# A change to a kernel

A Trainium2 kernel in Tile for eight cores. Each change is traced through the code before it is run; then its result is given, and at the end why.

## The inputs

From the reference program:

~~~python
D_MODEL = 1024
BATCH = 1
SEQ = 1024
DEPTH = 1
HEAD_DIM = 64
MIX_WIDTH = D_MODEL
RWKV_WIDTH = 3 * D_MODEL // 8
LRU_WIDTH = D_MODEL // 4
SBA_WIDTH = MIX_WIDTH - RWKV_WIDTH - LRU_WIDTH
RWKV_HEADS = RWKV_WIDTH // HEAD_DIM
LRU_BLOCKS = LRU_WIDTH // HEAD_DIM
SBA_HEADS = SBA_WIDTH // HEAD_DIM
DECAY_RANK = 64
ICLR_RANK = 64
GATE_RANK = 128
RWKV_GN_EPS = 64e-5
CONV_WIDTH = 4
LRU_C = 8.0
SBA_BLOCK = 128
RWKV_COLS = 3 * RWKV_WIDTH + DECAY_RANK + ICLR_RANK + GATE_RANK
LRU_COLS = 2 * LRU_WIDTH
SBA_COLS = 3 * SBA_WIDTH
IN_COLS = RWKV_COLS + LRU_COLS + SBA_COLS
N_EXPERTS = 16
N_GROUPS = 4
EXPERTS_PER_GROUP = N_EXPERTS // N_GROUPS
TOP_K = 2
D_EXPERT = 512
MOE_BLOCK = 256
ALPHA = (2.0 * DEPTH) ** 0.25
BETA = (8.0 * DEPTH) ** -0.25
LN_EPS = 1e-5
RMS_EPS = 1e-6
kernel_name = 'hymba_rwkv7_rglru_stickbreak_grouped_moe'
~~~

The reference program's inputs, by name, type and shape, before any split over the cores:

~~~text
x: bfloat16 [1, 1024, 1024]
w_in: bfloat16 [1, 1024, 3072]
shift_mu: bfloat16 [1, 1408]
rwkv_w0: bfloat16 [1, 384]
rwkv_w_up: bfloat16 [1, 64, 384]
rwkv_a0: bfloat16 [1, 384]
rwkv_a_up: bfloat16 [1, 64, 384]
rwkv_g_up: bfloat16 [1, 128, 384]
rwkv_k_k: bfloat16 [1, 384]
rwkv_k_a: bfloat16 [1, 384]
rwkv_r_k: bfloat16 [1, 384]
rwkv_ln_g: bfloat16 [1, 384]
rwkv_ln_b: bfloat16 [1, 384]
lru_conv_w: bfloat16 [1, 4, 256]
lru_conv_b: bfloat16 [1, 256]
lru_wa: bfloat16 [1, 4, 64, 64]
lru_ba: bfloat16 [1, 256]
lru_wx: bfloat16 [1, 4, 64, 64]
lru_bx: bfloat16 [1, 256]
lru_lambda: bfloat16 [1, 256]
lru_norm_g: bfloat16 [1, 256]
sba_norm_g: bfloat16 [1, 384]
w_out: bfloat16 [1, 1024, 1024]
ln1_g: bfloat16 [1, 1024]
ln1_b: bfloat16 [1, 1024]
ln2_g: bfloat16 [1, 1024]
ln2_b: bfloat16 [1, 1024]
router_w: bfloat16 [1024, 16]
router_b: bfloat16 [16]
exp_w_gate: bfloat16 [1, 16, 1024, 512]
exp_w_up: bfloat16 [1, 16, 1024, 512]
exp_w_down: bfloat16 [1, 16, 512, 1024]
~~~

## The kernel

This version passes the check below.

~~~python
from contextlib import ExitStack
from concourse import mybir
import concourse.bass as bass
AF = mybir.ActivationFunctionType
OP = mybir.AluOpType
AX = mybir.AxisListType
BF = mybir.dt.bfloat16
F32 = mybir.dt.float32
I32 = mybir.dt.int32
FH = mybir.dt.float16
FR = mybir.dt.float32r
ALPHA = 2.0 ** 0.25
GRP = [list(range(8))]
CDEC = 0.6065306597126334
TAP = None
CAP = 192
SIG, LNE = "sigmoid_and_others", "natural_log_exp_and_others"
def input_shard_spec():
    e = ("core_a", "core_b", "hbm")
    return {
        "exp_w_gate": (None, e, None, None),
        "exp_w_up": (None, e, None, None),
        "exp_w_down": (None, e, None, None),
    }
def kernel(tc, ins, outs):
    with ExitStack() as es:
        _body(tc, ins, outs, es)
def _body(tc, ins, outs, es):
    nc = tc.nc
    out = outs[0]
    S, G = nc.scalar, nc.gpsimd
    class Ord:
        def __init__(self, eng, on):
            self.eng, self.on = eng, on
        def __getattr__(self, n):
            f = getattr(self.eng, n)
            def g(*a, **k):
                i = f(*a, **k)
                return tc.keep_in_program_order(i) if self.on else i
            return g
    T, V = Ord(nc.tensor, True), Ord(nc.vector, False)
    def tap(name, ap):
        if TAP is not None:
            TAP(tc, name, ap)
    wp_es, wk_es = ExitStack(), ExitStack()
    cst = es.enter_context(tc.sbuf_pool(name="cst", bufs=1))
    wk = wk_es.enter_context(tc.sbuf_pool(name="wk", bufs=1))
    wp = wp_es.enter_context(tc.sbuf_pool(name="wp", bufs=1, side="right"))
    ps_es = ExitStack()
    ps = ps_es.enter_context(tc.psum_pool(name="ps", bufs=1))
    def C(shape, dt, name):
        return cst.tile(shape, dt, name=name)
    def W(shape, dt, name):
        return wk.tile(shape, dt, name=name)
    def PS(shape=None, dt=F32, tag="g"):
        return ps.tile(shape or [128, 512], dt, name=tag, tag=tag, bufs={"g": 5, "z": 2, "t": 1}[tag])
    def bc(ap, shape, axis):
        return ap.unsqueeze(axis).to_broadcast(shape)
    NOSYNC = mybir.DependencyInfo(mybir.DependencyClass.NoSync, mybir.DependencyReason.DATA)
    phs = {"cur": [], "pre": None}
    def after(b, a):
        tc.add_manual_dep(b.ins, a.ins.name, NOSYNC, reason="order")
    def phase(setname):
        pre = S.preload_act_table_set(setname)
        for a in phs["cur"]:
            after(pre, a)
        phs["cur"], phs["pre"] = [], pre
    def ACT(*a, **k):
        r = S.activation(*a, **k)
        if phs["pre"] is not None:
            after(r, phs["pre"])
        phs["cur"].append(r)
        return r
    tij = C([128, 128], F32, "tij")
    tc.keep_in_program_order(
        G.iota(tij[:], pattern=[[1, 128]], base=0, channel_multiplier=-1, allow_small_or_imprecise_dtypes=True))
    sh = [128, 3, 128]
    w_in = wp.tile([128, 8, 3072], BF, name="w_in")
    wsrc = ins["w_in"][0].rearrange("(k p) c -> p k c", p=128)
    def load_w(eng, c0, c1):
        return eng.dma_start(out=w_in[:, :, c0:c1], in_=wsrc[:, :, c0:c1])
    wa_up = W([128, 384], BF, "wa_up")
    g_up = W([128, 384], BF, "g_up")
    pv1 = wp.tile([34, 128], BF, name="pv1")
    pv2 = wp.tile([14, 128], BF, name="pv2")
    pv3 = wp.tile([5, 128], BF, name="pv3")
    rows = {}
    r0 = 0
    psrc = {}
    for j, grp in enumerate([[
        ("mu", ins["shift_mu"][0], 11), ("w0", ins["rwkv_w0"][0], 3), ("a0", ins["rwkv_a0"][0], 3),
        ("k_k", ins["rwkv_k_k"][0], 3), ("k_a", ins["rwkv_k_a"][0], 3), ("r_k", ins["rwkv_r_k"][0], 3),
        ("ln_g", ins["rwkv_ln_g"][0], 3), ("ln_b", ins["rwkv_ln_b"][0], 3),
        ("lam", ins["lru_lambda"][0], 2)], [
        ("cw", ins["lru_conv_w"][0].flatten(), 8), ("cb", ins["lru_conv_b"][0], 2),
        ("ba", ins["lru_ba"][0], 2), ("bx", ins["lru_bx"][0], 2)], [
        ("lng", ins["lru_norm_g"][0], 2), ("sng", ins["sba_norm_g"][0], 3)]]):
        r0 = 0
        for n, src, nr in grp:
            rows[n] = (j, r0, nr)
            psrc[n] = src
            r0 += nr
    def load_p(eng, n):
        j, a, k = rows[n]
        eng.dma_start(out=(pv1, pv2, pv3)[j][a:a + k, :], in_=psrc[n].rearrange("(r p) -> r p", p=128))
    nc.scalar.dma_start(out=wa_up[0:64, :], in_=ins["rwkv_w_up"][0])
    nc.scalar.dma_start(out=wa_up[64:128, :], in_=ins["rwkv_a_up"][0])
    load_w(nc.scalar, 1152, 1408)
    nc.scalar.dma_start(out=g_up[:], in_=ins["rwkv_g_up"][0])
    pid_s = nc.sync.partition_id()
    x_own = C([128, 1024], BF, "x_own")
    nc.sync.dma_start(out=x_own[:], in_=ins["x"][0, bass.ds(pid_s * 128, 128), :])
    x_halo = wp.tile([4, 1024], BF, name="x_halo")
    nc.sync.dma_start(out=x_halo[:], in_=ins["x"][0, bass.ds((pid_s * 128 + 1020) % 1024, 4), :])
    for n in ("mu", "k_k", "k_a", "r_k"):
        load_p(nc.gpsimd, n)
    for n in ("w0", "a0", "lam", "ln_g", "ln_b"):
        load_p(nc.sync, n)
    lw2 = W([128, 2, 2, 128], BF, "lw2")
    V.memset(lw2[:], 0.0)
    for q, nm in enumerate(["lru_wa", "lru_wx"]):
        for u in range(2):
            hb = 64 * u
            nc.gpsimd.dma_start(out=lw2[hb:hb + 64, q, :, hb:hb + 64],
                                in_=ins[nm][0].rearrange("(i u) a b -> u a i b", u=2)[u])
    for cc_ in [(1664, 1920), "cw", "cb", "ba", "bx", (1408, 1664), (384, 768), (2304, 2688), (2688, 3072),
                "lng", "sng", (0, 384), (768, 1152), (1920, 2304)]:
        if isinstance(cc_, str):
            load_p(nc.sync, cc_)
        else:
            load_w(nc.sync, *cc_)
    ident = C([128, 128], BF, "ident")
    V.tensor_scalar(ident[:], tij[:], 0.0, None, OP.is_equal)
    identh = C([128, 128], FH, "identh")
    V.tensor_scalar(identh[:], tij[:], 0.0, None, OP.is_equal)
    identf = C([128, 128], F32, "identf")
    V.tensor_scalar(identf[:], tij[:], 0.0, None, OP.is_equal)
    mask4 = C([128, 4, 128], BF, "mask4")
    for q in range(4):
        V.tensor_scalar(mask4[:, q, :], tij[:], 0.0, None, OP.is_ge if q % 2 else OP.is_gt)
    ti = wp.tile([128, 128], I32, name="ti", tag="ti")
    ji = wp.tile([128, 128], I32, name="ji")
    G.iota(ti[:], pattern=[[0, 128]], base=0, channel_multiplier=1)
    G.iota(ji[:], pattern=[[1, 128]], base=0, channel_multiplier=0)
    xo = wp.tile([128, 128], I32, name="xo")
    V.tensor_tensor(xo[:], ti[:], ji[:], OP.bitwise_xor)
    xs = wp.tile([128, 128], F32, name="xs", tag="ti")
    V.tensor_copy(xs[:], xo[:])
    V.scalar_tensor_tensor(xs[:], tij[:], 0.0, xs[:], OP.is_lt, OP.mult)
    ge = wp.tile([128, 8, 128], BF, name="ge")
    for l in range(8):
        V.tensor_scalar(ge[:, l, :], xs[:], float(2 ** l), None, OP.is_ge)
    lm = C([128, 7, 128], BF, "lm")
    V.tensor_tensor(lm[:], ge[:, 0:7, :], ge[:, 1:8, :], OP.subtract)
    bones = C([128, 128], BF, "bones")
    bonesf = wp.tile([128, 128], F32, name="bonesf")
    for t_ in (bones, bonesf):
        V.memset(t_[:], 0.0)
        V.memset(t_[0:64, 0:64], 1.0)
        V.memset(t_[64:128, 64:128], 1.0)
    cenf = wp.tile([128, 128], F32, name="cenf")
    V.scalar_tensor_tensor(cenf[:], bonesf[:], -1.0 / 64, identf[:], OP.mult, OP.add)
    bonesr = C([128, 128], FR, "bonesr")
    V.tensor_copy(bonesr[:], bonesf[:])
    cenr = C([128, 128], FR, "cenr")
    V.tensor_copy(cenr[:], cenf[:])
    id64 = C([128, 64], F32, "id64")
    V.tensor_add(id64[:], identf[:, 0:64], identf[:, 64:128])
    rst = wp.tile(sh, BF, name="rst")
    V.memset(rst[:], 1.0)
    V.memset(rst[:, :, 0:1], 0.0)
    ctab = C([128, 8], F32, "ctab")
    ktab = C([128, 5], F32, "ktab")
    G.iota(ktab[:], pattern=[[CAP, 5]], base=CAP, channel_multiplier=0, allow_small_or_imprecise_dtypes=True)
    G.iota(ctab[:], pattern=[[128, 8]], base=0, channel_multiplier=0, allow_small_or_imprecise_dtypes=True)
    pid_v = nc.vector.partition_id()
    thr = C([128, 1], F32, "thr")
    V.tensor_copy(thr[:], ctab[:, bass.ds(pid_v, 1)])
    hm = C([128, 1], F32, "hm")
    V.tensor_scalar(hm[:], thr[:], 0.0, None, OP.is_gt)
    def const(v, name):
        t = C([128, 1], F32, name)
        V.memset(t[:], v)
        return t
    ep6, ep4, ep5, l10 = const(1e-6, "ep6"), const(64e-5, "ep4"), const(1e-5, "ep5"), const(6.931471805599453, "l10")
    ones = C([128, 128], BF, "ones")
    V.memset(ones[:], 1.0)
    iotaC = C([128, CAP], BF, "iotaC")
    G.iota(iotaC[:], pattern=[[1, CAP]], base=0, channel_multiplier=0, allow_small_or_imprecise_dtypes=True)
    tri4 = C([128, 4, 4], F32, "tri4")
    V.memset(tri4[:], 0.0)
    for i in range(1, 4):
        V.memset(tri4[:, i, 0:i], 1.0)
    zer = C([128, 128], F32, "zer")
    V.memset(zer[:], 0.0)
    SA = W([128, 8, 3, 64], FH, "SA")
    V.memset(SA[:, 0], 0.0)
    e1 = W([128, 3, 129], F32, "e1")
    V.memset(e1[:, :, 0:1], 1.0)
    carr = W([128, 2, 9], F32, "carr")
    V.memset(carr[:], 0.0)
    xT = W([128, 8, 132], BF, "xT")
    pt = PS([128, 8, 128], BF)
    for k in range(8):
        T.transpose(pt[:, k, :], x_own[:, k * 128:(k + 1) * 128], ident[:])
    V.tensor_copy(xT[:, :, 4:132], pt[:])
    ph = PS([128, 8, 4], BF)
    for k in range(8):
        T.transpose(ph[:, k, :], x_halo[:, k * 128:(k + 1) * 128], ident[0:4, 0:4])
    V.tensor_scalar(xT[:, :, 0:4], ph[:], hm[:], None, OP.mult)
    pvT_ps = PS([128, 34], BF)
    T.transpose(pvT_ps[:], pv1[:], ident[0:34, 0:34])
    pvT = C([128, 34], F32, "pvT")
    pvT2 = C([128, 14], F32, "pvT2")
    pvT3 = C([128, 5], F32, "pvT3")
    V.tensor_copy(pvT[:], pvT_ps[:])
    def prm(n, i=None):
        j, a, k = rows[n]
        t_ = (pvT, pvT2, pvT3)[j]
        return t_[:, a:a + k] if i is None else t_[:, a + i:a + i + 1]
    omu = C([128, 11], F32, "omu")
    V.tensor_scalar(omu[:], prm("mu"), -1.0, 1.0, OP.mult, OP.add)
    oka = C([128, 3], F32, "oka")
    V.tensor_scalar(oka[:], prm("k_a"), -1.0, 1.0, OP.mult, OP.add)
    phase(LNE)
    c8 = C([128, 2], F32, "c8")
    lt0 = C([128, 2], F32, "lt0")
    lt1 = C([128, 2], F32, "lt1")
    S.activation(lt0[:], prm("lam"), AF.Abs)
    ACT(lt0[:], lt0[:], AF.Exp, scale=-1.0)
    ACT(lt0[:], lt0[:], AF.Ln, bias=1.0)
    V.tensor_scalar(lt1[:], prm("lam"), -1.0, 0.0, OP.mult, OP.max)
    V.tensor_add(lt0[:], lt0[:], lt1[:])
    V.tensor_scalar(c8[:], lt0[:], 8.0, None, OP.mult)
    phase(SIG)
    smask = W([128, 1024], BF, "smask")
    for c in range(2):
        sidx = wp.tile([128, 512], F32, name="sidx")
        G.iota(sidx[:], pattern=[[1, 512]], base=512 * c, channel_multiplier=-1, allow_small_or_imprecise_dtypes=True)
        V.tensor_scalar(smask[:, c * 512:(c + 1) * 512], sidx[:], thr[:], -1e30, OP.is_ge, OP.mult)
    def proj(c0, dst, lo):
        for k in range(8):
            T.matmul(dst, lhsT=w_in[:, k, c0:c0 + 128], rhs=xT[:, k, lo:132], start=(k == 0), stop=(k == 7))
    def shifted(c0, m, dst):
        p = PS([128, 132])
        proj(c0, p[:], 0)
        tmp = wk.tile([128, 128], F32, name="shtmp", bufs=3)
        S.activation(tmp[:], p[:, 4:132], AF.Copy, scale=omu[:, m:m + 1])
        V.scalar_tensor_tensor(dst, p[:, 3:131], prm("mu", m), tmp[:], OP.mult, OP.add)
    def t3(name, dt=F32):
        return wk.tile(sh, dt, name=name, tag="t3", bufs=6)
    dwa = W([128, 128], F32, "dwa")
    shifted(1152, 9, dwa[:])
    dgr = W([128, 128], F32, "dgr")
    shifted(1280, 10, dgr[:])
    dwb = W([128, 128], FH, "dwb")
    ACT(dwb[0:64, :], dwa[0:64, :], AF.Tanh)
    V.tensor_copy(dwb[64:128, :], dwa[64:128, :])
    dgb = W([128, 128], FH, "dgb")
    ACT(dgb[:], dgr[:], AF.Sigmoid)
    pvT2_ps = PS([128, 14], BF)
    T.transpose(pvT2_ps[:], pv2[:], ident[0:14, 0:14])
    V.tensor_copy(pvT2[:], pvT2_ps[:])
    s2 = [128, 2, 128]
    xin = W([128, 2, 132], F32, "xin")
    px = PS([128, 2, 132])
    for i in range(2):
        proj(1664 + i * 128, px[:, i, :], 0)
    S.copy(xin[:], px[:])
    gin = W(s2, F32, "gin")
    pg = PS(s2)
    for i in range(2):
        proj(1408 + i * 128, pg[:, i, :], 4)
    S.copy(gin[:], pg[:])
    xc = W(s2, F32, "xc")
    for i in range(2):
        V.tensor_scalar(xc[:, i, :], xin[:, i, 1:129], prm("cw", i), prm("cb", i), OP.mult, OP.add)
        for j in range(1, 4):
            V.scalar_tensor_tensor(xc[:, i, :], xin[:, i, 1 + j:129 + j], prm("cw", 2 * j + i), xc[:, i, :], OP.mult, OP.add)
    xcb = W(s2, BF, "xcb")
    S.copy(xcb[:], xc[:])
    pw, pa = PS(sh), PS(sh)
    for i in range(3):
        cs = slice(i * 128, (i + 1) * 128)
        T.matmul(pw[:, i, :], lhsT=wa_up[0:64, cs], rhs=dwb[0:64, :], start=True, stop=True)
        T.matmul(pa[:, i, :], lhsT=wa_up[64:128, cs], rhs=dwb[64:128, :], start=True, stop=True)
    sg = W(sh, F32, "sg")
    aT = W(sh, F32, "aT")
    for i in range(3):
        ACT(sg[:, i, :], pw[:, i, :], AF.Sigmoid, bias=prm("w0", i))
    for i in range(3):
        ACT(aT[:, i, :], pa[:, i, :], AF.Sigmoid, bias=prm("a0", i))
    Lc = t3("Lc")
    V.tensor_tensor_scan(Lc[:].rearrange("p a b -> p (a b)"), rst[:].rearrange("p a b -> p (a b)"),
                         sg[:].rearrange("p a b -> p (a b)"), 0.0, OP.mult, OP.add)
    pgt = PS(sh)
    for i in range(3):
        T.matmul(pgt[:, i, :], lhsT=g_up[:, i * 128:(i + 1) * 128], rhs=dgb[:], start=True, stop=True)
    gT = W(sh, F32, "gT")
    S.copy(gT[:], pgt[:])
    kT = W(sh, F32, "kT")
    for i in range(3):
        shifted(384 + i * 128, 3 + i, kT[:, i, :])
    kk = t3("kk")
    V.tensor_tensor(kk[:], kT[:], bc(prm("k_k"), sh, 2), OP.mult)
    kq = t3("kq", FR)
    S.activation(kq[:], kk[:], AF.Square)
    k2 = W(sh, F32, "k2")
    for i in range(3):
        G.tensor_scalar(k2[:, i, :], aT[:, i, :], prm("k_a", i), oka[:, i:i + 1], OP.mult, OP.add)
    G.tensor_tensor(k2[:], k2[:], kT[:], OP.mult)
    kvs = W([128, 768], FH, "kvs")
    pk = PS(sh)
    for i in range(3):
        proj(2304 + i * 128, pk[:, i, :], 4)
    S.copy(kvs[:, 0:384], pk[:])
    pvv = PS([128, 384])
    for k in range(8):
        T.matmul(pvv[:], lhsT=xT[:, k, 4:132], rhs=w_in[:, k, 2688:3072], start=(k == 0), stop=(k == 7))
    V.tensor_copy(kvs[:, 384:768], pvv[:])
    pga = PS([128, 2, 2, 128])
    for q in range(2):
        for i in range(2):
            T.matmul(pga[:, q, i, :], lhsT=lw2[:, q, i, :], rhs=xcb[:, i, :], start=True, stop=True)
    ga = W(s2, F32, "ga")
    gx = W(s2, F32, "gx")
    uu = W(s2, F32, "uu")
    for i in range(2):
        ACT(ga[:, i, :], pga[:, 0, i, :], AF.Sigmoid, bias=prm("ba", i))
        ACT(gx[:, i, :], pga[:, 1, i, :], AF.Sigmoid, bias=prm("bx", i))
        V.tensor_scalar(uu[:, i, :], ga[:, i, :], c8[:, i:i + 1], None, OP.mult)
    gl2 = W(s2, F32, "gl2")
    G.tensor_tensor(gl2[:], gin[:], gin[:], OP.mult)
    G.tensor_scalar(gl2[:], gl2[:], 0.044715, 1.0, OP.mult, OP.add)
    G.tensor_tensor(gl2[:], gl2[:], gin[:], OP.mult)
    tu = W(s2, F32, "tu")
    ACT(tu[:], uu[:], AF.Tanh)
    ACT(gl2[:], gl2[:], AF.Tanh, scale=0.7978845608028654)
    G.tensor_scalar(gl2[:], gl2[:], 0.5, 0.5, OP.mult, OP.add)
    G.tensor_tensor(gl2[:], gl2[:], gin[:], OP.mult)
    pss = PS(sh)
    T.matmul(pss[:], lhsT=bonesr[:], rhs=kq[:], start=True, stop=True)
    kin = t3("kin")
    V.tensor_scalar(kin[:], pss[:], 1e-24, None, OP.max)
    kv = W([128, 8, 768], FH, "kv")
    with tc.collective(replica_groups=GRP, shared_outs=[kv[:]], sems=1) as cc:
        (recv,) = cc.sems
        cc.remote_dma_broadcast_einops(kv[:], kvs[:], remote_sem=recv, repeat="R p f -> S p R f")
        cc.wait_inc(recv, 16, acquire=[kv[:]])
    rT = W(sh, F32, "rT")
    for i in range(3):
        shifted(i * 128, i, rT[:, i, :])
    vT = W(sh, F32, "vT")
    for i in range(3):
        shifted(768 + i * 128, 6 + i, vT[:, i, :])
    pvT3_ps = PS([128, 5], BF)
    T.transpose(pvT3_ps[:], pv3[:], ident[0:5, 0:5])
    V.tensor_copy(pvT3[:], pvT3_ps[:])
    qT = W(sh, FH, "qT")
    pq = PS(sh)
    for i in range(3):
        proj(1920 + i * 128, pq[:, i, :], 4)
    S.copy(qT[:], pq[:])
    w_out = C([128, 5, 1024], BF, "w_out")
    lnb = C([128, 4, 1024], BF, "lnb")
    rw = C([128, 8, 16], BF, "rw")
    rb = C([128, 16], BF, "rb")
    w_outr = C([128, 3, 1024], FR, "w_outr")
    for t_ in (w_out[:, 0, 0:1], lnb[:, 0, 0:1], lnb[:, 1, 0:1], lnb[:, 2, 0:1], lnb[:, 3, 0:1], rw[:, 0, 0:1],
               rb[:, 0:1], w_outr[:, 0, 0:1]):
        V.tensor_copy(t_, kv[:, 0, 0:1])
    wo_src = ins["w_out"][0].rearrange("(k p) c -> p k c", p=128)
    nc.sync.dma_start(out=w_out[:], in_=wo_src[:, 3:8, :])
    for i, n in enumerate(["ln1_g", "ln1_b", "ln2_g", "ln2_b"]):
        nc.sync.dma_start(out=lnb[:, i, :], in_=ins[n][0:1, :].to_broadcast([128, 1024]))
    nc.sync.dma_start(out=rw[:], in_=ins["router_w"][:, :].rearrange("(k p) e -> p k e", p=128))
    nc.sync.dma_start(out=rb[:], in_=ins["router_b"][:].unsqueeze(0).to_broadcast([128, 16]))
    nc.gpsimd.dma_start(out=w_outr[:], in_=wo_src[:, 0:3, :])
    wp_es.close()
    we = es.enter_context(tc.sbuf_pool(name="we", bufs=1, side="right", reuse_waits="tile"))
    sb = wk_es.enter_context(tc.sbuf_pool(name="sb", bufs=1, side="right", reuse_waits="tile"))
    wg = we.tile([128, 2, 8, 512], BF, name="wg")
    wu = we.tile([128, 2, 8, 512], BF, name="wu")
    for e in range(2):
        V.tensor_copy(wg[:, e, 0, 0:1], kv[:, e, 0:1])
        V.tensor_copy(wu[:, e, 0, 0:1], kv[:, e, 0:1])
        nc.sync.dma_start(out=wg[:, e], in_=ins["exp_w_gate"][0, e].rearrange("(k p) c -> p k c", p=128))
        nc.sync.dma_start(out=wu[:, e], in_=ins["exp_w_up"][0, e].rearrange("(k p) c -> p k c", p=128))
    phase(LNE)
    T.on = False
    lgb = C([16, 128], BF, "lgb")
    V.tensor_copy(lgb[0:16, 0:1], kv[0:16, 0, 0:1])
    nc.sync.dma_start(out=lgb[0:8, :], in_=ins["ln1_g"][0].rearrange("(r p) -> r p", p=128))
    nc.sync.dma_start(out=lgb[8:16, :], in_=ins["ln1_b"][0].rearrange("(r p) -> r p", p=128))
    em = t3("em")
    ACT(em[:], Lc[:], AF.Exp, scale=CDEC)
    ACT(e1[:, :, 1:129], Lc[:], AF.Exp, scale=-CDEC)
    gam = e1[:, :, 128]
    ACT(kin[:], kin[:], AF.Ln, scale=1048576.0)
    ACT(kin[:], kin[:], AF.Exp, scale=-0.5, bias=l10[:])
    kkn = t3("kkn")
    V.tensor_tensor(kkn[:], kk[:], kin[:], OP.mult)
    bT = t3("bT")
    V.tensor_tensor(bT[:], kkn[:], aT[:], OP.mult)
    AR = W([128, 3, 2, 128], FR, "AR")
    bt = W(sh, FR, "bt")
    V.tensor_tensor(bt[:], bT[:], em[:], OP.mult)
    V.scalar_tensor_tensor(AR[:, :, 0, :], kkn[:], -1.0, e1[:, :, 0:128], OP.mult, OP.mult)
    kt = W(sh, FR, "kt")
    V.tensor_tensor(kt[:], k2[:], em[:], OP.mult)
    V.tensor_tensor(AR[:, :, 1, :], rT[:], e1[:, :, 1:129], OP.mult)
    at16 = W(sh, FH, "at16")
    G.tensor_copy(at16[:], AR[:, :, 0, :].bitcast(F32))
    vb = W(sh, FH, "vb")
    G.tensor_scalar(vb[:], vT[:], 1.0 / 256, None, OP.mult)
    btg = W(sh, FH, "btg")
    ktg = W(sh, FH, "ktg")
    G.tensor_tensor(btg[:], bt[:].bitcast(F32), bc(gam, sh, 2), OP.mult)
    G.tensor_tensor(ktg[:], kt[:].bitcast(F32), bc(gam, sh, 2), OP.mult)
    la = W(s2, F32, "la")
    ACT(la[:], uu[:], AF.Exp, scale=-1.0)
    den = W(s2, F32, "den")
    G.tensor_scalar(den[:], tu[:], 2.0, 1e-18, OP.mult, OP.max)
    ACT(den[:], den[:], AF.Ln)
    ACT(tu[:], tu[:], AF.Ln, bias=1.0)
    G.tensor_tensor(den[:], den[:], tu[:], OP.subtract)
    ACT(den[:], den[:], AF.Exp, scale=0.5)
    G.tensor_tensor(gx[:], gx[:], xc[:], OP.mult)
    G.tensor_tensor(den[:], den[:], gx[:], OP.mult)
    phase(SIG)
    ys = W(sh, F32, "ys")
    hstate = {}
    def sba_z(h):
        i, b = h // 2, 64 * (h % 2)
        keep = sb.tile([128, 1024], F32, name="keep", bufs=2)
        for c in (1, 0):
            p = PS(tag="z")
            T.matmul(p[:], lhsT=ident[:], rhs=smask[:, c * 512:(c + 1) * 512], start=True, stop=False)
            T.matmul(p[:].rearrange("p (a b) -> p a b", a=4), lhsT=qT[b:b + 64, i, :],
                     rhs=kv[b:b + 64, 4 * c:4 * c + 4, i * 128:(i + 1) * 128], start=False, stop=True)
            ACT(keep[:, c * 512:(c + 1) * 512], p[:], AF.Sigmoid, scale=-0.125)
        pin = sb.tile([128, 1025], F32, name="pin", bufs=2)
        G.memset(pin[:, 1024:1025], 1.0)
        att = sb.tile([128, 1024], FH, name="att", bufs=3)
        hstate[h] = (keep, pin, att)
    def sba_scan(h, cs=(3, 2, 1, 0)):
        keep, pin, att = hstate[h]
        for c in cs:
            lo, hi = c * 256, (c + 1) * 256
            V.tensor_tensor_scan(pin[:, lo:hi][:, ::-1], keep[:, lo:hi][:, ::-1], zer[:, 0:1].to_broadcast([128, 256]),
                                 pin[:, hi:hi + 1], OP.mult, OP.add)
            (V if h == 5 else G).tensor_tensor(att[:, lo:hi], pin[:, lo + 1:hi + 1], pin[:, lo:hi], OP.subtract)
    aTts = {}
    def sba_tr(h):
        att = hstate[h][2]
        pt_ = PS([128, 8, 128], FH, tag="t")
        for j in (4, 5, 6, 7, 0, 1, 2, 3):
            T.transpose(pt_[:, j, :], att[:, j * 128:(j + 1) * 128], identh[:])
        aTt = sb.tile([128, 8, 128], FH, name="aTt", bufs=2)
        S.copy(aTt[:], pt_[:])
        aTts[h] = aTt
    def sba_pv(h, late=False):
        i, b = h // 2, 64 * (h % 2)
        aTt = aTts[h]
        pos = PS([128, 128], tag="z" if late else "t")
        for j in range(8):
            T.matmul(pos[b:b + 64, :], lhsT=kv[:, j, 384 + h * 64:384 + (h + 1) * 64], rhs=aTt[:, j, :],
                     start=(j == 0), stop=(j == 7))
        (S.copy if late else V.tensor_copy)(ys[b:b + 64, i, :], pos[b:b + 64, :])
    def sba_out(h):
        sba_tr(h)
        sba_pv(h)
    WM = W([128, 2, 3, 4, 128], FH, "WM")
    X = [W(sh, FH, "X%d" % i) for i in range(2)]
    XT = [W(sh, FH, "XT%d" % i) for i in range(2)]
    idb = bc(ident[:], sh, 1)
    tok = W([128, 4, 384], FH, "tok")
    def to_tok(q, src, eng):
        p = PS(sh, FH)
        for i in range(3):
            T.transpose(p[:, i, :], src[:, i, :], identh[:])
        eng(tok[:, q, :].rearrange("p (a b) -> p a b", a=3), p[:])
    for u in range(2):
        p = PS(sh)
        for q in range(3):
            i, b = q, 64 * u
            T.matmul(p[:, q, :], lhsT=bt[b:b + 64, i, :], rhs=AR[b:b + 64, i, 0, :], start=True, stop=True)
        V.tensor_tensor(WM[:, u, :, 0, :], p[:], bc(mask4[:, 0, :], sh, 1), OP.mult)
        p0 = PS(sh)
        for q in range(3):
            i, b = q, 64 * u
            T.matmul(p0[:, q, :], lhsT=AR[b:b + 64, i, 0, :], rhs=bt[b:b + 64, i, :], start=True, stop=True)
        V.tensor_tensor(X[u][:], p0[:], bc(lm[:, 0, :], sh, 1), OP.mult)
        p2 = PS(sh)
        for q in range(3):
            T.matmul(p2[:, q, :], lhsT=X[u][:, q, :], rhs=identh[:], start=True, stop=True)
        V.tensor_tensor(XT[u][:], p2[:], idb, OP.add)
        V.tensor_tensor(X[u][:], X[u][:], idb, OP.add)
    def scores(qm, lhs, ri, eng):
        for u in range(2):
            p = PS(sh)
            for q in range(3):
                i, b = q, 64 * u
                T.matmul(p[:, q, :], lhsT=lhs[b:b + 64, i, :], rhs=AR[b:b + 64, i, ri, :], start=True, stop=True)
            dst = WM[:, u, :, qm, :]
            mb = bc(mask4[:, qm, :], sh, 1)
            if eng is V:
                V.tensor_tensor(dst, p[:], mb, OP.mult)
            else:
                S.copy(dst, p[:])
                G.tensor_tensor(dst, dst, mb, OP.mult)
    R = [W(sh, FH, "R%d" % i) for i in range(2)]
    hl = W(s2, F32, "hl")
    ac = W(s2, F32, "ac")
    lst = W([128, 2, 2], F32, "lst")
    def extra(l):
        if l == 1:
            scores(2, kt, 0, V)
            to_tok(3, vb, S.copy)
            to_tok(0, at16, S.copy)
        elif l == 2:
            for u in range(2):
                p = PS([128, 3, 64])
                for q in range(3):
                    h = 2 * q + u
                    T.matmul(p[:, q, :], lhsT=WM[:, u, q, 2, :], rhs=tok[:, 3, h * 64:(h + 1) * 64], start=True, stop=True)
                S.copy(R[u][:, :, 64:128], p[:])
                G.tensor_copy(R[u][:, :, 0:64], tok[:, 0, :].rearrange("p (q u d) -> p u q d", u=2, d=64)[:, u])
        elif l == 3:
            to_tok(1, btg, S.copy)
            to_tok(2, ktg, S.copy)
        elif l == 4:
            V.on = True
            for i in range(2):
                V.tensor_tensor_scan(hl[:, i, :], la[:, i, :], den[:, i, :], 0.0, OP.mult, OP.add)
                V.tensor_tensor_scan(ac[:, i, :], la[:, i, :], zer[:], 1.0, OP.mult, OP.add)
                G.tensor_copy(lst[:, i, 0:1], ac[:, i, 127:128])
                G.tensor_copy(lst[:, i, 1:2], hl[:, i, 127:128])
            V.on = False
        elif l == 5:
            scores(1, bt, 1, V)
        elif l == 6:
            scores(3, kt, 1, V)
    for l in range(1, 7):
        for u in range(2):
            pw_ = PS(sh)
            for q in range(3):
                T.matmul(pw_[:, q, :], lhsT=WM[:, u, q, 0, :], rhs=X[u][:, q, :], start=True, stop=True)
            Wt = wk.tile(sh, FH, name="Wt", bufs=4)
            V.tensor_tensor(Wt[:], pw_[:], bc(lm[:, l, :], sh, 1), OP.mult)
            pxt = PS(sh)
            for q in range(3):
                T.matmul(pxt[:, q, :], lhsT=identh[:], rhs=XT[u][:, q, :], start=True, stop=False)
                T.matmul(pxt[:, q, :], lhsT=Wt[:, q, :], rhs=XT[u][:, q, :], start=False, stop=True)
            if l < 6:
                px_ = PS(sh)
                for q in range(3):
                    T.matmul(px_[:, q, :], lhsT=identh[:], rhs=X[u][:, q, :], start=True, stop=False)
                    T.matmul(px_[:, q, :], lhsT=XT[u][:, q, :], rhs=Wt[:, q, :], start=False, stop=True)
                S.copy(X[u][:], px_[:])
            S.copy(XT[u][:], pxt[:])
        extra(l)
    PQ = [W(sh, FH, "PQ%d" % i) for i in range(2)]
    for u in range(2):
        p = PS(sh)
        for q in range(3):
            T.matmul(p[:, q, :], lhsT=XT[u][:, q, :], rhs=R[u][:, q, :], start=True, stop=True)
        (V.tensor_copy if u else S.copy)(PQ[u][:], p[:])
    snd = W([128, 392], FH, "snd")
    GH = snd[:, 0:384].rearrange("p (a b) -> p a b", a=3)
    dg = W([128, 3, 64], F32, "dg")
    for i in range(3):
        G.tensor_scalar(dg[:, i, :], id64[:], gam[:, i:i + 1], None, OP.mult)
    pgh = PS(sh)
    for h in range(6):
        i, b, u, q = h // 2, 64 * (h % 2), h % 2, h // 2
        hs = slice(h * 64, (h + 1) * 64)
        T.matmul(pgh[b:b + 64, i, 0:64], lhsT=PQ[u][:, q, 0:64], rhs=tok[:, 1, hs], start=True, stop=True)
        T.matmul(pgh[b:b + 64, i, 64:128], lhsT=tok[:, 1, hs], rhs=PQ[u][:, q, 64:128], start=True, stop=False)
        gh_p = T.matmul(pgh[b:b + 64, i, 64:128], lhsT=tok[:, 2, hs], rhs=tok[:, 3, hs], start=False, stop=True)
    gh_v = V.tensor_tensor(GH[:, :, 0:64], pgh[:, :, 0:64], dg[:], OP.add)
    gh_s = S.copy(GH[:, :, 64:128], pgh[:, :, 64:128])
    lsf = lst[:].rearrange("p a b -> p (a b)")
    G.tensor_copy(snd[:, 384:388], lsf)
    G.tensor_tensor(snd[:, 388:392], lsf, snd[:, 384:388], OP.subtract)
    rcv = W([128, 8, 392], FH, "rcv")
    with tc.collective(replica_groups=GRP, shared_outs=[rcv[:]], sems=1) as cc:
        (recv,) = cc.sems
        cc.remote_dma_broadcast_einops(rcv[:], snd[:], remote_sem=recv, repeat="R p f -> S p R f")
        cc.wait_inc(recv, 16, acquire=[rcv[:]])
    for h in range(5):
        if h < 4:
            sba_z(h)
        if h >= 1:
            sba_scan(h - 1)
        if 2 <= h <= 3:
            sba_out(h - 2)
    with tc.issue_after(gh_v.ins), tc.issue_after(gh_s.ins), tc.issue_after(gh_p.ins):
        sba_z(4)
        sba_z(5)
    YL = W(sh, FH, "YL")
    py = PS(sh)
    po = PS(sh)
    for h in range(6):
        i, b, u, q = h // 2, 64 * (h % 2), h % 2, h // 2
        hs = slice(h * 64, (h + 1) * 64)
        T.matmul(py[b:b + 64, i, :], lhsT=PQ[u][:, q, 0:64], rhs=WM[:, u, q, 1, :], start=True, stop=True)
        T.matmul(po[b:b + 64, i, :], lhsT=PQ[u][:, q, 64:128], rhs=WM[:, u, q, 1, :], start=True, stop=False)
        T.matmul(po[b:b + 64, i, :], lhsT=tok[:, 3, hs], rhs=WM[:, u, q, 3, :], start=False, stop=True)
    V.tensor_tensor(YL[:], py[:], AR[:, :, 1, :].bitcast(F32), OP.add)
    oL = W(sh, F32, "oL")
    S.mul(oL[:], po[:], 256.0)
    phase(LNE)
    rk = t3("rk")
    G.tensor_tensor(rk[:], rT[:], k2[:], OP.mult)
    rkb = W(sh, BF, "rkb")
    G.tensor_tensor(rkb[:], rk[:], bc(prm("r_k"), sh, 2), OP.mult)
    pbo = PS(sh)
    T.matmul(pbo[:], lhsT=bones[:], rhs=rkb[:], start=True, stop=True)
    gb = W(sh, F32, "gb")
    V.tensor_tensor(gb[:], pbo[:], vT[:], OP.mult)
    G.tensor_tensor(gb[:], gb[:], bc(prm("ln_b"), sh, 2), OP.add)
    G.tensor_tensor(gb[:], gb[:], gT[:], OP.mult)
    glg = W(sh, F32, "glg")
    G.tensor_tensor(glg[:], gT[:], bc(prm("ln_g"), sh, 2), OP.mult)
    V.on = True
    sba_scan(4)
    T.on = True
    for j in range(7):
        gh = rcv[:, j, 0:384].rearrange("p (a b) -> p a b", a=3)
        if j == 0:
            V.tensor_copy(SA[:, 1], gh[:, :, 64:128])
            continue
        p = PS([128, 3, 64])
        for h in range(6):
            i, b = h // 2, 64 * (h % 2)
            T.matmul(p[b:b + 64, i, :], lhsT=gh[b:b + 64, i, 0:64], rhs=SA[b:b + 64, j, i, :], start=True, stop=True)
        V.tensor_tensor(SA[:, j + 1], p[:], gh[:, :, 64:128], OP.add)
        if j <= 4:
            sba_scan(5, (4 - j,))
        if j in (2, 3, 6):
            sba_pv({2: 2, 3: 3, 6: 4}[j], True)
        if j in (1, 2, 5):
            sba_tr({1: 2, 2: 3, 5: 4}[j])
    V.on = False
    S0 = W([128, 3, 64], FH, "S0")
    V.tensor_copy(S0[:], SA[:, bass.ds(pid_v, 1)].squeeze(1))
    po2 = PS(sh)
    for h in range(6):
        i, b = h // 2, 64 * (h % 2)
        T.matmul(po2[b:b + 64, i, :], lhsT=S0[b:b + 64, i, :], rhs=YL[b:b + 64, i, :], start=True, stop=True)
    T.on = False
    oT = t3("oT", FR)
    V.scalar_tensor_tensor(oT[:], po2[:], 256.0, oL[:], OP.mult, OP.add)
    yR = C(sh, FR, "yR")
    yT = C([128, 5, 128], FH, "yT")
    pm = PS(sh)
    T.matmul(pm[:], lhsT=cenr[:], rhs=oT[:], start=True, stop=True)
    oq = t3("oq", FR)
    S.activation(oq[:], pm[:], AF.Square)
    pm2 = PS(sh)
    T.matmul(pm2[:], lhsT=bonesr[:], rhs=oq[:], start=True, stop=True)
    ors = t3("ors")
    ACT(ors[:], pm2[:], AF.Ln, scale=1.0 / 64, bias=ep4[:])
    og = t3("og")
    V.tensor_tensor(og[:], pm[:], glg[:], OP.mult)
    ACT(ors[:], ors[:], AF.Exp, scale=-0.5)
    sba_tr(5)
    sba_pv(5, True)
    V.tensor_tensor(og[:], og[:], ors[:], OP.mult)
    V.tensor_tensor(yR[:], og[:], gb[:], OP.add)
    ysq = t3("ysq", FR)
    S.activation(ysq[:], ys[:], AF.Square)
    pm4 = PS(sh)
    T.matmul(pm4[:], lhsT=bonesr[:], rhs=ysq[:], start=True, stop=True)
    yrs = t3("yrs")
    ACT(yrs[:], pm4[:], AF.Ln, scale=1.0 / 64, bias=ep6[:])
    ACT(yrs[:], yrs[:], AF.Exp, scale=-0.5)
    V.tensor_tensor(ys[:], ys[:], yrs[:], OP.mult)
    V.tensor_tensor(yT[:, 2:5, :], ys[:], bc(prm("sng"), sh, 2), OP.mult)
    rl_f = W([128, 8, 4], F32, "rl_f")
    V.tensor_tensor(rl_f[:], rcv[:, :, 384:388], rcv[:, :, 388:392], OP.add)
    hin = W([128, 2], F32, "hin")
    yl = W(s2, F32, "yl")
    for i in range(2):
        V.tensor_tensor_scan(carr[:, i, 1:9], rl_f[:, :, 2 * i], rl_f[:, :, 2 * i + 1], 0.0, OP.mult, OP.add)
    V.tensor_copy(hin[:], carr[:, :, bass.ds(pid_v, 1)].squeeze(2))
    for i in range(2):
        V.scalar_tensor_tensor(yl[:, i, :], ac[:, i, :], hin[:, i:i + 1], hl[:, i, :], OP.mult, OP.add)
    G.tensor_tensor(yl[:], yl[:], gl2[:], OP.mult)
    yq = W(s2, FR, "yq")
    S.activation(yq[:], yl[:], AF.Square)
    pm3 = PS(s2)
    T.matmul(pm3[:], lhsT=bonesr[:], rhs=yq[:], start=True, stop=True)
    yls = W(s2, F32, "yls")
    ACT(yls[:], pm3[:], AF.Ln, scale=1.0 / 64, bias=ep6[:])
    ACT(yls[:], yls[:], AF.Exp, scale=-0.5)
    G.tensor_tensor(yl[:], yl[:], yls[:], OP.mult)
    G.tensor_tensor(yT[:, 0:2, :], yl[:], bc(prm("lng"), s2, 2), OP.mult)
    tap("yR", yR[:].bitcast(F32))
    tap("yT", yT[:])
    wk_es.close()
    ps_es.close()
    ps = es.enter_context(tc.psum_pool(name="ps2", bufs=8))
    def PS(shape=None, dt=F32):
        return ps.tile(shape or [128, 512], dt, name="g")
    mo = es.enter_context(tc.sbuf_pool(name="mo", bufs=1, reuse_waits="tile"))
    def M(shape, dt, name, tag=None):
        return mo.tile(shape, dt, name=name, tag=tag or name)
    wd = M([128, 2, 4, 1024], BF, "wd")
    for e in range(2):
        nc.sync.dma_start(out=wd[:, e], in_=ins["exp_w_down"][0, e].rearrange("(k p) c -> p k c", p=128))
    HS = [slice(0, 512), slice(512, 1024)]
    def norm_stats(xp, n, c, st):
        V.bn_stats(st[:, c, :], xp[:, HS[c]])
    def norm_scale(st, n):
        mv = M([128, 2], F32, "mv%d" % n)
        V.bn_aggr(mv[:], st[:])
        rs = M([128, 1], F32, "rs%d" % n)
        ACT(rs[:], mv[:, 1:2], AF.Ln, bias=ep5[:])
        ACT(rs[:], rs[:], AF.Exp, scale=-0.5)
        return mv, rs
    def norm_half(xp, c, mv, rs, gi, dst, tmp):
        V.scalar_tensor_tensor(tmp, xp[:, HS[c]], mv[:, 0:1], lnb[:, gi, HS[c]], OP.subtract, OP.mult)
        V.scalar_tensor_tensor(dst, tmp, rs[:], lnb[:, gi + 1, HS[c]], OP.mult, OP.add)
    xp1 = M([128, 1024], F32, "xp1")
    st1 = M([128, 2, 6], F32, "st1")
    for c in range(2):
        p = PS()
        for k in (2, 3, 4, 0, 1):
            T.matmul(p[:], lhsT=yT[:, k, :], rhs=w_out[:, k, HS[c]], start=(k == 2), stop=False)
        for k in range(3):
            T.matmul(p[:], lhsT=yR[:, k, :], rhs=w_outr[:, k, HS[c]], start=False, stop=(k == 2))
        V.scalar_tensor_tensor(xp1[:, HS[c]], x_own[:, HS[c]], ALPHA, p[:], OP.mult, OP.add)
        norm_stats(xp1, 1, c, st1)
    plg = PS([128, 16], BF)
    T.transpose(plg[:], lgb[:], ident[0:16, 0:16])
    lgT = M([128, 16], F32, "lgT")
    V.tensor_copy(lgT[:], plg[:])
    grw = M([128, 8, 16], F32, "grw")
    G.tensor_tensor(grw[:], rw[:], bc(lgT[:, 0:8], [128, 8, 16], 2), OP.mult)
    lbr = [mo.tile([128, 4, 128], BF, name="lbr", bufs=2) for _ in range(2)]
    for c in range(2):
        G.tensor_copy(lbr[c][:], bc(lgT[:, 8 + 4 * c:12 + 4 * c], [128, 4, 128], 2))
    pcb = PS([128, 16])
    for k in range(8):
        T.matmul(pcb[:], lhsT=lbr[k // 4][:, k % 4, :], rhs=rw[:, k, :], start=(k == 0), stop=(k == 7))
    cbr = M([128, 16], F32, "cbr")
    V.tensor_tensor(cbr[:], pcb[:], rb[:], OP.add)
    mv1, rs1 = norm_scale(st1, 1)
    nmr = M([128, 1], F32, "nmr")
    V.scalar_tensor_tensor(nmr[:], mv1[:, 0:1], -1.0, rs1[:], OP.mult, OP.mult)
    xh = M([128, 1024], F32, "xh")
    for c in range(2):
        ACT(xh[:, HS[c]], xp1[:, HS[c]], AF.Identity, scale=rs1[:], bias=nmr[:])
    xs1 = [M([128, 512], BF, "xs1%d" % c) for c in range(2)]
    xtm = [M([128, 512], F32, "xtm%d" % c) for c in range(2)]
    xa = [M([128, 8, 512], BF, "xa%d" % c) for c in range(2)]
    gts = M([128, 16], BF, "gts")
    gta = M([128, 8, 16], BF, "gta")
    for c in range(2):
        norm_half(xp1, c, mv1, rs1, 0, xs1[c][:], xtm[c][:])
    x1T = M([128, 8, 128], F32, "x1T")
    for c in range(2):
        p = PS([128, 4, 128])
        for k in range(4):
            T.transpose(p[:, k, :], xh[:, (4 * c + k) * 128:(4 * c + k + 1) * 128], identf[:])
        S.copy(x1T[:, 4 * c:4 * c + 4, :], p[:])
    x1 = M([128, 1024], F32, "x1")
    G.tensor_tensor(x1[:], xh[:], lnb[:, 0, :], OP.mult)
    G.tensor_tensor(x1[:], x1[:], lnb[:, 1, :], OP.add)
    tap("x1", x1[:])
    pl = PS([128, 16])
    for k in range(8):
        T.matmul(pl[:], lhsT=x1T[:, k, :], rhs=grw[:, k, :], start=(k == 0), stop=(k == 7))
    lg = M([128, 4, 4], F32, "lg")
    lg2 = lg[:].rearrange("p a b -> p (a b)")
    V.tensor_tensor(lg2, pl[:], cbr[:], OP.add)
    nmx = M([128, 1], F32, "nmx")
    V.tensor_reduce(nmx[:], lg2, AX.X, OP.max, negate=True)
    ex = M([128, 4, 4], F32, "ex")
    ACT(ex[:].rearrange("p a b -> p (a b)"), lg2, AF.Exp, bias=nmx[:])
    s444 = [128, 4, 4, 4]
    cmpg = M(s444, F32, "cmpg")
    cmpe = M(s444, F32, "cmpe")
    exi = ex[:].unsqueeze(3).to_broadcast(s444)
    exj = ex[:].unsqueeze(2).to_broadcast(s444)
    V.tensor_tensor(cmpg[:], exj, exi, OP.is_gt)
    V.tensor_tensor(cmpe[:], exj, exi, OP.is_equal)
    V.tensor_tensor(cmpe[:], cmpe[:], tri4[:].unsqueeze(1).to_broadcast(s444), OP.mult)
    V.tensor_tensor(cmpg[:], cmpg[:], cmpe[:], OP.add)
    rk4 = M([128, 4, 4], F32, "rk4")
    V.tensor_reduce(rk4[:], cmpg[:], AX.X, OP.add)
    es_ = M([128, 4, 4], F32, "es_")
    V.scalar_tensor_tensor(es_[:], rk4[:], 1.5, ex[:], OP.is_lt, OP.mult)
    gs = M([128, 4], F32, "gs")
    V.tensor_reduce(gs[:], es_[:], AX.X, OP.add)
    s44 = [128, 4, 4]
    gg = M(s44, F32, "gg")
    ge_ = M(s44, F32, "ge_")
    gi_ = gs[:].unsqueeze(2).to_broadcast(s44)
    gj_ = gs[:].unsqueeze(1).to_broadcast(s44)
    V.tensor_tensor(gg[:], gj_, gi_, OP.is_gt)
    V.tensor_tensor(ge_[:], gj_, gi_, OP.is_equal)
    V.tensor_tensor(ge_[:], ge_[:], tri4[:], OP.mult)
    V.tensor_tensor(gg[:], gg[:], ge_[:], OP.add)
    rg = M([128, 4], F32, "rg")
    V.tensor_reduce(rg[:], gg[:], AX.X, OP.add)
    rgs = M([128, 4], F32, "rgs")
    V.reciprocal(rgs[:], gs[:])
    V.scalar_tensor_tensor(rgs[:], rg[:], 0.5, rgs[:], OP.is_lt, OP.mult)
    gate = M(s44, F32, "gate")
    V.tensor_tensor(gate[:], es_[:], rgs[:].unsqueeze(2).to_broadcast(s44), OP.mult)
    tap("gate", gate[:].rearrange("p a b -> p (a b)"))
    V.tensor_copy(gts[:], gate[:].rearrange("p a b -> p (a b)"))
    with tc.collective(replica_groups=GRP, shared_outs=[xa[0][:], xa[1][:], gta[:]], sems=3) as cc:
        for c in range(2):
            cc.remote_dma_broadcast_einops(xa[c][:], xs1[c][:], remote_sem=cc.sems[c], repeat="R p f -> S p R f")
        cc.remote_dma_broadcast_einops(gta[:], gts[:], remote_sem=cc.sems[2], repeat="R p f -> S p R f")
        cc.wait_inc(cc.sems[2], 16, acquire=[gta[:]])
        for c in range(2):
            cc.wait_inc(cc.sems[c], 16, acquire=[xa[c][:]])
    gown = M([128, 8, 2], F32, "gown")
    V.tensor_copy(gown[:], gta[:, :, bass.ds(pid_v * 2, 2)])
    sel = M([128, 8, 2], BF, "sel")
    V.tensor_scalar(sel[:], gown[:], 0.0, None, OP.is_gt)
    prk = PS([128, 2, 8, 2])
    T.matmul(prk[:, 0], lhsT=mask4[:, 0, :], rhs=sel[:], start=True, stop=True)
    T.matmul(prk[:, 1], lhsT=ones[:], rhs=sel[:], start=True, stop=True)
    tot = M([128, 8, 2], F32, "tot")
    V.tensor_copy(tot[:], prk[:, 1])
    cum = M([128, 8, 2], F32, "cum")
    for e in range(2):
        V.tensor_tensor_scan(cum[:, :, e], tot[:, :, e], zer[:, 0:8], 0.0, OP.add, OP.add)
    rnk = M([128, 8, 2], F32, "rnk")
    V.tensor_tensor(rnk[:], cum[:], tot[:], OP.subtract)
    V.tensor_tensor(rnk[:], prk[:, 0], rnk[:], OP.add)
    V.scalar_tensor_tensor(rnk[:], rnk[:], 1.0, sel[:], OP.add, OP.mult)
    V.tensor_scalar(rnk[:], rnk[:], -1.0, None, OP.add)
    mxc = M([128, 1], F32, "mxc")
    V.tensor_reduce(mxc[:], cum[:, 7, :], AX.X, OP.max)
    npf = M([128, 5], F32, "npf")
    V.tensor_scalar(npf[:], ktab[:], mxc[:], None, OP.is_lt)
    npc = M([128, 1], F32, "npc")
    V.tensor_reduce(npc[:], npf[:], AX.X, OP.add)
    npi = M([128, 1], I32, "npi")
    V.tensor_copy(npi[:], npc[:])
    corr = M([128, 2, 8, 512], BF, "corr")
    for c in range(2):
        G.memset(corr[:, c], 0.0)
    part = [M([128, 8, 512], BF, "part%d" % c) for c in range(2)]
    def moe_front():
        Sel = M([128, 8, 2, CAP], BF, "Sel")
        SelG = M([128, 8, 2, CAP], BF, "SelG")
        for r in range(8):
            for e in range(2):
                V.tensor_scalar(Sel[:, r, e, :], iotaC[:], rnk[:, r, e:e + 1], None, OP.is_equal)
        xg = M([128, 8, 2, CAP], BF, "xg")
        for d in range(8):
            p = PS([128, 2, CAP])
            for r in range(8):
                T.matmul(p[:], lhsT=xa[d // 4][:, r, (d % 4) * 128:(d % 4 + 1) * 128], rhs=Sel[:, r],
                         start=(r == 0), stop=(r == 7))
            (V.tensor_copy if d % 2 else S.copy)(xg[:, d], p[:])
        for r in range(8):
            for e in range(2):
                V.tensor_scalar(SelG[:, r, e, :], iotaC[:], rnk[:, r, e:e + 1], gown[:, r, e:e + 1], OP.is_equal, OP.mult)
        hT = M([128, 4, 2 * CAP], BF, "hT")
        for m in range(4):
            ms = slice(m * 128, (m + 1) * 128)
            pg_ = PS([128, 2, CAP])
            pu_ = PS([128, 2, CAP])
            for e in range(2):
                for k in range(8):
                    T.matmul(pg_[:, e, :], lhsT=wg[:, e, k, ms], rhs=xg[:, k, e, :], start=(k == 0), stop=(k == 7))
            for e in range(2):
                for k in range(8):
                    T.matmul(pu_[:, e, :], lhsT=wu[:, e, k, ms], rhs=xg[:, k, e, :], start=(k == 0), stop=(k == 7))
            sl = mo.tile([128, 2 * CAP], F32, name="sl", bufs=2)
            ACT(sl[:], pg_[:].rearrange("p a b -> p (a b)"), AF.Silu)
            V.tensor_tensor(hT[:, m, :], sl[:], pu_[:].rearrange("p a b -> p (a b)"), OP.mult)
        sgt = M([128, 3, 8, 128], BF, "sgt")
        for j in range(3):
            p = PS([128, 8, 128], BF)
            for r in range(8):
                T.transpose(p[:, r, :], SelG[:, r].rearrange("p a b -> p (a b)")[:, j * 128:(j + 1) * 128], ident[:])
            (V.tensor_copy if j % 2 else S.copy)(sgt[:, j], p[:])
        return hT, sgt
    def moe_back(hT, sgt, c, evac):
        yb = M([128, 3, 512], BF, "yb%d" % c)
        for j in range(3):
            p = PS()
            for (a, b, e) in ([(0, 128, 0)], [(0, 64, 0), (64, 128, 1)], [(0, 128, 1)])[j]:
                for m in range(4):
                    T.matmul(p[a:b, :], lhsT=hT[:, m, j * 128 + a:j * 128 + b], rhs=wd[:, e, m, HS[c]],
                             start=(m == 0), stop=(m == 3))
            (V.tensor_copy if j % 2 else S.copy)(yb[:, j, :], p[:])
        for r in range(8):
            p = PS()
            for j in range(3):
                T.matmul(p[:], lhsT=sgt[:, j, r, :], rhs=yb[:, j, :], start=(j == 0), stop=(j == 2))
            evac(c, r, p)
    extra_passes = nc.values_load(npi[0:1, 0:1], min_val=0, max_val=5)
    with tc.If(extra_passes > 0):
        with tc.For_i(0, extra_passes):
            V.tensor_scalar(rnk[:], rnk[:], float(-CAP), None, OP.add)
            hT, sgt = moe_front()
            def acc(c, r, p):
                V.tensor_tensor(corr[:, c, r, :], p[:], corr[:, c, r, :], OP.add)
            for c in range(2):
                moe_back(hT, sgt, c, acc)
        V.scalar_tensor_tensor(rnk[:], npc[:].unsqueeze(2).to_broadcast([128, 8, 2]), float(CAP), rnk[:], OP.mult, OP.add)
    phase("silu_and_others")
    hT, sgt = moe_front()
    xp2 = M([128, 1024], F32, "xp2", "xp1")
    st2 = M([128, 2, 6], F32, "st2")
    from concourse.kernels.custom_comms.mesh import tile_mesh_reducescatter_device
    red = [M([128, 512], BF, "red%d" % c) for c in range(2)]
    for c in range(2):
        def evac(c, r, p):
            V.tensor_tensor(part[c][:, r, :], p[:], corr[:, c, r, :], OP.add)
        moe_back(hT, sgt, c, evac)
        tile_mesh_reducescatter_device(tc, red[c][:], part[c][:], "R p S f -> S p f", replica_groups=GRP)
        V.scalar_tensor_tensor(xp2[:, HS[c]], x1[:, HS[c]], ALPHA, red[c][:], OP.mult, OP.add)
        norm_stats(xp2, 2, c, st2)
    phase(LNE)
    mv2, rs2 = norm_scale(st2, 2)
    xo2 = [M([128, 512], BF, "xo2%d" % c, "xs1%d" % c) for c in range(2)]
    fin = [M([128, 8, 512], BF, "fin%d" % c, "xa%d" % c) for c in range(2)]
    for c in range(2):
        norm_half(xp2, c, mv2, rs2, 2, xo2[c][:], xtm[c][:])
    with tc.collective(replica_groups=GRP, shared_outs=[fin[0][:], fin[1][:]], sems=2) as cc:
        for c in range(2):
            cc.remote_dma_broadcast_einops(fin[c][:], xo2[c][:], remote_sem=cc.sems[c], repeat="R p f -> S p R f")
        for c in range(2):
            cc.wait_inc(cc.sems[c], 16, acquire=[fin[c][:]])
    for c in range(2):
        nc.sync.dma_start(out=out[0, :, HS[c]].rearrange("(r p) f -> p r f", p=128), in_=fin[c][:])
~~~

## The check

Each version is built for the chip and then run in the instruction-level simulator with its race detector on. The run must end, and the outputs must be finite and agree with the reference within bounds. A version can fail by a data race, a semaphore race, a deadlock, NaN or inf, wrong values, a read of memory that it has not written, or a refusal by the build. The simulator fills memory that was never written with NaN and refuses most reads of bytes that still belong to an earlier tile. Tile gives a tile its slot at its first write; tiles of one tag take their slots in the order in which the code first writes them, while other ready work may be reordered; a deadlock over slots is found when the kernel is built. The race detector takes semaphore waits and drains, with what follows from them, as order. Queue order serves between TensorE's matmuls and transposes, except in the row-tile case below; on another engine it does not order a compute instruction's write after an earlier compute instruction's read, whatever the distance. It also counts as data races, when nothing orders them, two engines on one PSUM bank and 32-partition quadrant, reads included; two matmuls from different row tiles of one tiling mode into one bank and quadrant; and two Pool instructions in which different Q7 cores both read or both write the same 16 partitions, the cores being counted from each operand's start partition. A wait on an engine's compute instruction covers its earlier compute instructions. Most reads of SBUF or PSUM bytes last written under another tensor's name are refused, padding included.

## Change 1, to the kernel above

~~~diff
--- before.py
+++ after.py
@@ -1,6 +1,8 @@
 from contextlib import ExitStack
 from concourse import mybir
 import concourse.bass as bass
+from concourse.libnrt import PhysicalAddress, logical_to_physical_core_id
+from concourse.kernels.custom_comms.operand import get_peer_info
 AF = mybir.ActivationFunctionType
 OP = mybir.AluOpType
 AX = mybir.AxisListType
@@ -930,9 +932,17 @@
     for c in range(2):
         norm_half(xp2, c, mv2, rs2, 2, xo2[c][:], xtm[c][:])
     with tc.collective(replica_groups=GRP, shared_outs=[fin[0][:], fin[1][:]], sems=2) as cc:
-        for c in range(2):
-            cc.remote_dma_broadcast_einops(fin[c][:], xo2[c][:], remote_sem=cc.sems[c], repeat="R p f -> S p R f")
-        for c in range(2):
-            cc.wait_inc(cc.sems[c], 16, acquire=[fin[c][:]])
+        for arm in tc.SwitchCoreId([mybir.EngineType.Pool], n=128):
+            node, first = arm.pa.node_id, arm.logical - arm.logical % 8
+            chip = [PhysicalAddress.from_phys(logical_to_physical_core_id(first + r, node), node_id=node) for r in range(8)]
+            rank = arm.logical % 8
+            to = get_peer_info(arm.pa, chip[0])
+            for c in range(2):
+                cc.remote_dma(fin[c][:, rank, :], xo2[c][:], remote_sem=cc.sems[c], pid=to.peer_pid,
+                              routing_id=to.peer_routing_id, dma_engine_mask=to.peer_dma_mask)
+            if rank == 0:
+                inc = sum(bin(get_peer_info(pa, chip[0]).peer_dma_mask).count("1") for pa in chip)
+                for c in range(2):
+                    cc.wait_inc(cc.sems[c], inc, acquire=[fin[c][:]])
     for c in range(2):
         nc.sync.dma_start(out=out[0, :, HS[c]].rearrange("(r p) f -> p r f", p=128), in_=fin[c][:])
~~~

### Trace

1. The diff, in order.
   - Hunk 1 adds two imports, `PhysicalAddress, logical_to_physical_core_id` and `get_peer_info`. No buffer is touched.
   - Hunk 2 keeps the `tc.collective` header with `shared_outs=[fin[0][:], fin[1][:]]` and `sems=2`. It removes two `remote_dma_broadcast_einops` calls (every core to all eight) and two unconditional `wait_inc(cc.sems[c], 16, acquire=[fin[c][:]])`.
   - It adds a `tc.SwitchCoreId([Pool], n=128)` with one arm per logical core. Each arm issues two `cc.remote_dma` into `fin[c][:, rank, :]` of `chip[0]`, and two `wait_inc` only under `if rank == 0`.
   - The two closing `nc.sync.dma_start(out=out[0, :, HS[c]]..., in_=fin[c][:])` are unchanged context, outside the switch.
   - Touched: `fin0` and `fin1` (tags `xa0`, `xa1`), sources `xo20` and `xo21` (tags `xs10`, `xs11`), and two semaphores.

2. Arm arithmetic. For logical 0: `first = 0 - 0 = 0`, `rank = 0`, and `chip` lists cores 0..7. For logical 5: `first = 0`, `rank = 5`. For logical 127: `first = 127 - 7 = 120`, `rank = 7`. On a run of eight cores the arms taken are 0..7. `to = get_peer_info(arm.pa, chip[0])` is the route to rank 0 in every arm.

3. Shapes. `fin[c]` is [128, 8, 512] BF, so `fin[c][:, rank, :]` is [128, 512] BF. The source `xo2[c][:]` is [128, 512] BF. Both are SBUF, with equal shape and dtype, so no cast is involved. Partitions come from dim 0 on both sides, as the Trainium skill's SBUF page asks of an operand. The later step stays in the row: rank 7 covers elements 3584..4095 of 4096.

4. Who writes the source? `norm_half(xp2, c, mv2, rs2, 2, xo2[c][:], xtm[c][:])` writes all 512 columns of `xo2[c]` on VectorE before the collective. The name `xo2` is the one read. Its slot was held by `xs1[c]`, last read by the earlier broadcast. This source is the same as the old broadcast's, and Tile sees both accesses.

5. Does rank 0 receive all of `fin`? Senders 0..7 write slices 0..7, so for each c the blocks [0:512), [512:1024), and so on up to [3584:4096) are filled. The union is 4096 elements per partition, the complete tile. The slices are disjoint, so no two senders touch the same bytes.

6. Semaphore count on rank 0. `inc` sums the number of bits in `peer_dma_mask` over the eight senders, and each sender passes the same kind of mask as `dma_engine_mask`. The Trainium skill's DMA page says that each engine a DMA uses posts its own +1 after its data. A count by engines therefore fits eight senders, provided that `remote_dma` posts one per mask bit. The old constant was 16 for eight senders, which is two each. The body of `remote_dma` is left out, so the equality cannot be proved, but both sides of it come from the same function. `sems[0]` and `sems[1]` are separate, one per c, so neither wait can be met by the other half's increments.

7. Can rank 0's wait hang? All eight arms send before the only wait, and the `rank == 0` arm also sends its own two before waiting. There is no cycle in the printed lines. Ranks 1..7 have no wait left, and nothing sends to their two semaphores.

8. Order on rank 0 between `xa` and `fin`. `fin[c]` takes the slot of `xa[c]`, 8 × 512 × 2 = 8192 bytes per partition. Peers may write it only once rank 0 has finished reading `xa`. That handshake belongs to `tc.collective` with `shared_outs`, which stays. The last readers of `xa` are the matmuls of `moe_front`, long before. The internals are not printed, and nothing in the diff removes this.

9. The removed waits, core by core. Before, each core r in 0..7 received eight blocks and waited for 16 on each semaphore, acquiring `fin[c]`. After, rank 0 keeps both waits. Ranks 1..7 lose both the waits and the incoming data: `to` is `chip[0]` in every arm, so no `remote_dma` has rank 3, say, as its destination.

10. Do ranks 1..7 still read `fin`? The closing loop is `for c in range(2): nc.sync.dma_start(out=out[0, :, HS[c]].rearrange("(r p) f -> p r f", p=128), in_=fin[c][:])`. It stands outside `for arm in`, with no test on the rank, so it is emitted for every core. Run by hand for rank 1 and c = 0, it reads all 8192 bytes per partition of `fin0`.

11. What do those bytes hold on rank 1? `fin = M([128, 8, 512], BF, "fin%d" % c, "xa%d" % c)` with `bufs=1` places `fin0` where `xa0` was. The last writes there are the eight blocks of `xs1[0]` brought in by the middle collective, `cc.remote_dma_broadcast_einops(xa[c][:], xs1[c][:], ...)`, under the name `xa0`. No instruction after that writes these bytes on rank 1. The local `remote_dma` names `fin[c][:, rank, :]`, but with `pid=to.peer_pid` the bytes land in rank 0's SBUF.

12. Could Tile's bookkeeping hide this? In the trace `fin[c]` gets its slot and the kernel can build. The simulator tracks real bytes, however. On rank 1 the bytes are last written as `xa0` and read as `fin0`, which is a read of bytes still belonging to an earlier tile. The one slice that rank 1 names, slice 1, is no exception.

13. Could the output of ranks 1..7 be ignored? Whether only rank 0's `out` is compared is not printed. That would settle the values, but not the refused read, which occurs at the DMA's source on each of those seven cores. If the read were let through, their `out` would hold the bf16 layer-1 activations instead of the layer-2 result, finite but wrong.

14. Other places. The `SwitchCoreId` names only Pool, and both the DMAs and the waits go through `cc`. Whether the builder accepts a wait in some arms only is not shown. On rank 0 the sync DMA follows the acquire of `fin[c]`, so no unordered read shows there. No PSUM or SBUF growth arises.

15. Weighing. The stale read on ranks 1..7 holds on every schedule, because no sender targets them and the output DMA is unconditional. A builder refusal over the arms or a count mismatch is possible, but rests on unseen code. The forecast is a refused read of `fin` bytes that still belong to `xa`, with a pass left only if that read is not checked and only rank 0's output counts.

Verdict before the run: it reads memory that it has not written, or goes out of bounds (chance of passing: 14 in 100).

### Result

The version read memory that it had not written, or went out of bounds.

~~~text
concourse.bass_interp.WorkerFailure: Worker process crashed during simulation: 3 (exit code 1), 4 (exit code 1), 5 (exit code 1), 6 (exit code 1), 7 (exit code 1)
Worker 3 raised RuntimeError: Attempt to read data for sbuf tensor fin0_2559 (id: 268) accessed memory that's potentially conflicting with
- xa0_1556 (line 711, id: 207)
(The other workers' errors are in this exception's `raised`, and on stderr.)
~~~

## Trying a fix

Steps 10 to 12 found it: on worker 3 the unconditional output DMA reads `fin0_2559` (id 268), whose bytes were last written as `xa0_1556` (line 711, id 207). The message names seven endings at most, workers 3 to 7. Only rank 0 may store `fin`.

~~~diff
--- before.py
+++ after.py
@@ -945,4 +945,8 @@
                 for c in range(2):
                     cc.wait_inc(cc.sems[c], inc, acquire=[fin[c][:]])
-    for c in range(2):
-        nc.sync.dma_start(out=out[0, :, HS[c]].rearrange("(r p) f -> p r f", p=128), in_=fin[c][:])
+    awi = M([128, 1], I32, "awi")
+    V.tensor_copy(awi[:], hm[:])
+    away = nc.values_load(awi[0:1, 0:1], min_val=0, max_val=1)
+    with tc.If(away < 1):
+        for c in range(2):
+            nc.sync.dma_start(out=out[0, :, HS[c]].rearrange("(r p) f -> p r f", p=128), in_=fin[c][:])
~~~

`hm` is 0 on core 0 and 1 on the others, so only the receiver of all eight slices reads `fin`, after its counts. The form copies the `extra_passes` branch, and `awi` adds one small tile. The main risk is that the check compares the outputs of ranks 1 to 7, which now stay unwritten; a mismatch between `inc` and the real increments could also show. A pass is somewhat likelier than not. Chance of passing: 62 in 100.

The patched version passed the check.

The pass confirms the stale read as the fault and `inc` as enough; nothing was run on a chip. The `tc.If` cures it: only rank 0, which receives all eight slices, reads `fin`. It gives up the stores to `out` on ranks 1 to 7; that the check needs only rank 0's output is likely, not proven. The cause's "The message names seven endings at most" is false: it lists five, workers 3 to 7.

## Why change 1 failed

The rule comes from the message and the stated check: most reads of bytes last written under another tensor's name are refused, as this output DMA's read was. Before the change the broadcast with `repeat="R p f -> S p R f"` protected these lines: it filled `fin[c]` on every core, so the unconditional output DMA had fresh bytes everywhere.

No missing wait is involved: after the join the reader waits for the largest count over the arms, and the other arms are padded up to it.

On a chip the read would return old, initialised `xa` data and leave rank 0 untouched: only the checker objects (not run).

The trace in hindsight. Steps 10 to 12 decided it.

Three statements about the waits are false. Step 7, "Ranks 1..7 have no wait left", and step 9, "Ranks 1..7 lose both the waits": in the failing version the reader after the join waits for the largest count over the arms on every core, and padding meets it. Step 7 also has the `rank == 0` arm wait after its sends, at "the only wait": `wait_inc` there only announces the count and holds no engine, and the wait falls on the output DMA after the join. The cause stands without these statements.

The result settles step 14's doubt: arms with unequal waits build. Step 6's count rested on the unprinted body of `remote_dma`; the patched version keeps the same `inc` and runs through. Step 13's question, whether only rank 0's `out` counts, is likely answered yes, since the patched version stores nothing to `out` on ranks 1 to 7 and passes. Step 8 rested on the unprinted handshake.

To carry over. When an all-to-all push is narrowed to fewer receivers, check on each core that no longer receives which later instructions still read the receive tile, and under which tensor's name its slot was last written.
